# A change to a kernel

A Trainium2 kernel in raw Bass. Each change is traced through the code before it is run; then its result is given, and at the end why.

## The inputs

From the reference program:

~~~python
D_MODEL = 1024
BATCH = 1
SEQ = 256
DEPTH = 1
HEAD_DIM = 128
H_DELTA = D_MODEL // HEAD_DIM
DK_DELTA = HEAD_DIM
DV_DELTA = HEAD_DIM
CONV_WIDTH = 4
CHUNK = 64
H_DIFF = D_MODEL // HEAD_DIM
DH_DIFF = HEAD_DIM // 2
DV_DIFF = HEAD_DIM
Q_BLOCK = 128
N_BUCKETS = 32
MAX_DISTANCE = 128
N_EXPERTS = 32
TOP_K = 4
D_FF = D_MODEL
SWIGLU_LIMIT = 7.0
SWIGLU_ALPHA = 1.702
EXPERT_BLOCK = 256
EPS = 1e-6
W_DELTA_QK = H_DELTA * DK_DELTA
W_DELTA_V = H_DELTA * DV_DELTA
W_DIFF_QK = H_DIFF * 2 * DH_DIFF
W_DIFF_V = H_DIFF * DV_DIFF
CONV_CH = 2 * W_DELTA_QK + W_DELTA_V
IN_SPLITS = (W_DELTA_QK, W_DELTA_QK, W_DELTA_V, W_DELTA_V, H_DELTA, H_DELTA,
             W_DIFF_QK, W_DIFF_QK, W_DIFF_V, D_MODEL, D_MODEL)
D_IN = sum(IN_SPLITS)
kernel_name = 'hybrid_gdn_diffattn_moe_block'
_drawn_inputs = setup_inputs
def setup_inputs(seed: int = 0) -> dict:
    key = jax.random.key(seed)
    ks = jax.random.split(key, 24)
    def nrm(k, shape, scale):
        return scale * jax.random.normal(k, shape, jnp.float32)
    dt = jnp.exp(jax.random.uniform(ks[5], (DEPTH, H_DELTA), jnp.float32, math.log(1e-3), math.log(1e-1)))
    return {
        'x': nrm(ks[0], (BATCH, SEQ, D_MODEL), 1.0),
        'g_mix': 1.0 + nrm(ks[1], (DEPTH, D_MODEL), 0.02),
        'w_in': nrm(ks[2], (DEPTH, D_MODEL, D_IN), D_MODEL ** -0.5),
        'b_gate': nrm(ks[3], (DEPTH, 2, D_MODEL), 0.1),
        'conv_w': nrm(ks[4], (DEPTH, CONV_WIDTH, CONV_CH), CONV_WIDTH ** -0.5),
        'a_log': jnp.log(jax.random.uniform(ks[6], (DEPTH, H_DELTA), jnp.float32, 1.0, 16.0)),
        'dt_bias': dt + jnp.log(-jnp.expm1(-dt)),
        'g_delta_out': 1.0 + nrm(ks[7], (DEPTH, DV_DELTA), 0.02),
        'q_norm': 1.0 + nrm(ks[8], (DEPTH, DH_DIFF), 0.02),
        'k_norm': 1.0 + nrm(ks[9], (DEPTH, DH_DIFF), 0.02),
        'lambda_q1': nrm(ks[10], (DEPTH, DH_DIFF), 0.1),
        'lambda_k1': nrm(ks[11], (DEPTH, DH_DIFF), 0.1),
        'lambda_q2': nrm(ks[12], (DEPTH, DH_DIFF), 0.1),
        'lambda_k2': nrm(ks[13], (DEPTH, DH_DIFF), 0.1),
        'g_subln': 1.0 + nrm(ks[14], (DEPTH, DV_DIFF), 0.02),
        'rel_bias': nrm(ks[15], (N_BUCKETS, H_DIFF), 0.5),
        'w_o': nrm(ks[16], (DEPTH, D_MODEL, D_MODEL), D_MODEL ** -0.5),
        'g_ffn': 1.0 + nrm(ks[17], (DEPTH, D_MODEL), 0.02),
        'w_router': nrm(ks[18], (DEPTH, D_MODEL, N_EXPERTS), D_MODEL ** -0.5),
        'b_router': nrm(ks[19], (DEPTH, N_EXPERTS), 0.01),
        'w_up': nrm(ks[20], (DEPTH, N_EXPERTS, D_MODEL, 2 * D_FF), D_MODEL ** -0.5),
        'b_up': nrm(ks[21], (DEPTH, N_EXPERTS, 2 * D_FF), 0.02),
        'w_down': nrm(ks[22], (DEPTH, N_EXPERTS, D_FF, D_MODEL), D_FF ** -0.5),
        'b_down': nrm(ks[23], (DEPTH, N_EXPERTS, D_MODEL), 0.02),
    }
def setup_inputs(seed=0):
    import zlib
    import numpy as np
    out = dict(_drawn_inputs(seed))
    spreads = {}
    factors = {'lambda_q1': 5.385, 'b_up': 5.65, 'b_down': 6.483, 'g_delta_out': 3.145}
    for name, (base, spread) in spreads.items():
        noise = np.random.default_rng([zlib.crc32(name.encode()), seed]).standard_normal(out[name].shape)
        drawn = base * np.exp(spread * noise) if base else spread * noise
        out[name] = __import__('jax').numpy.asarray(drawn.astype(out[name].dtype))
    for name, factor in factors.items():
        out[name] = (out[name] * factor).astype(out[name].dtype)
    return out
~~~

## The kernel

This version passes the check below. Parts that the changes do not touch are left out, as marked.

~~~python
import math
from contextlib import ExitStack
import concourse.bass as bass
import numpy as np
from concourse import mybir
F32 = mybir.dt.float32
BF16 = mybir.dt.bfloat16
I32 = mybir.dt.int32
U32 = mybir.dt.uint32
ALU = mybir.AluOpType
ACT = mybir.ActivationFunctionType
AX_X = mybir.AxisListType.X
P = 128
EPS = 1e-6
LAM_INIT = 0.8 - 0.6 * math.exp(-0.3 * 0)
LIMIT = 7.0
ALPHA = 1.702
MAX_DISTANCE = 128
TOP_K = 4
SLOTS = 64
FUTURE = -1e30
def bucket_ranges(n_buckets, seq):
    exact = n_buckets // 2
    n = np.arange(seq)
    nf = np.maximum(n, 1).astype(np.float32)
    far = exact + (np.log(nf / exact) / math.log(MAX_DISTANCE / exact) * (n_buckets - exact)).astype(np.int32)
    b = np.where(n < exact, n, np.minimum(far, n_buckets - 1))
    return [(int(n[b == i].min()), int(n[b == i].max())) for i in range(n_buckets)]
def block_kernel(nc, x, g_mix, w_in, b_gate, conv_w, a_log, dt_bias, g_delta_out, q_norm, k_norm,
                 lambda_q1, lambda_k1, lambda_q2, lambda_k2, g_subln, rel_bias, w_o, g_ffn,
                 w_router, b_router, w_up, b_up, w_down, b_down, out):
    _, T, D = x.shape
    NB = T // P
    KC = D // P
    H = D // P
    E = w_router.shape[2]
    F = w_down.shape[2]
    NBUCK = rel_bias.shape[0]
    assert NB == 2 and KC == 8 and F == D and E == 32
    C_Q, C_K, C_V, C_Z, C_BA = 0, D, 2 * D, 3 * D, 4 * D
    C_QD = 4 * D + 2 * H
    C_KD, C_VD, C_GA, C_GB = C_QD + D, C_QD + 2 * D, C_QD + 3 * D, C_QD + 4 * D
    GROUPS = [C_K, C_Q, C_V, C_QD, C_KD, C_VD, C_Z, C_GA, C_GB]
    NPIECE = 2 * len(GROUPS)
    QD, KD, VD, Z, GA, GB = range(6)
    def w_place(n):
        return 7 + n % 3
    RING = [0, 1, 2, 3, 4, 5, 6, 9, 7, 8]
    NSLOT = len(RING)
    SLABS = 6 * E
    per_slot = [(SLABS - i + NSLOT - 1) // NSLOT for i in range(NSLOT)]
    items_b = []
    for g in (QD, KD, VD, Z, GA):
        items_b += [(g, b, n) for n in range(2) for b in range(NB)]
    items_b += [(GB, b, n) for b in range(NB) for n in range(2)]
    no_b = {it: i for i, it in enumerate(items_b)}
    after = {}
    def put(i, *its):
        after.setdefault(i, []).extend(its)
# ... lines 60 to 87 left out
        after[i].sort(key=lambda it: {"a2": 0, "a1": 2}.get(it[0], 1))
# ... lines 89 to 101 left out
    USES_A = {"kq", "kt", "vt", "n2", "y1", "y2", "y3", "yt", "s1", "o0", "ks", "qs", "o1"}
    nA = {it: i for i, it in enumerate([it for it in sched if it[0] in USES_A])}
    nB = {it: i for i, it in enumerate([it for it in sched if it[0] in ("qt", "ktd")])}
    ROOTS = ["x", "k", "qd", "kd", "oa", "od", "r0", "r1"]
    ctx = ExitStack()
    with ctx:
        ctx.enter_context(nc.allow_non_contiguous_dma(reason="small parameter vectors"))
        def sb(name, shape, dt=F32):
            return ctx.enter_context(nc.sbuf_tensor(name, shape, dt))
        def sem(name):
            return ctx.enter_context(nc.semaphore(name))
        ring = sb("ring", [P, NSLOT, 4 * D])
# ... lines 114 to 119 left out
        ident, tri, negm, gdor, gsubr = (consts[:, i, :] for i in range(5))
        bup3 = sb("bup3", [99, 2 * D], BF16)
# ... lines 122 to 130 left out
        par = sb("par", [P, 112])
        wba = sb("wba", [P, KC, 2 * H])
        sm = sb("sm", [P, 600])
        nr_i = sb("nr_i", [1, 2], I32)
        def heads_of(ap):
            return ap.rearrange("p (b h j) -> p b h j", b=NB, h=H)
        kqT = ring[:, 0, :].rearrange("p (h b s j) -> p h b s j", h=H, b=NB, s=2)
        Vp = heads_of(ring[:, 1, 0:2 * D])
        EP = heads_of(ring[:, 1, 2 * D:])
# ... lines 140 to 147 left out
        bias5 = ring[:, 4, 2 * D:].rearrange("p (h k) -> p h k", h=H)
        par_rows = ring[:, 4, 2 * D:2 * D + P]
        rows2 = ring[0:19, 4, 2 * D + P:2 * D + 2 * P]
        lamrow = ring[:, 4, 2 * D + 2 * P:2 * D + 4 * P].rearrange("p (i d) -> p i d", i=4)
        rowbuf = ring[0:8, 4, 2 * D + 4 * P:2 * D + 4 * P + 416]
        raw = ring[:, 5, 0:768].rearrange("p (i t) -> p i t", i=3)
        acc = ring[:, 5, 768:1536].rearrange("p (i t) -> p i t", i=3)
        sg = ring[:, 5, 1536:2304].rearrange("p (i t) -> p i t", i=3)
        sqb = ring[:, 5, 2304:3328].rearrange("p (i t) -> p i t", i=4)
        atq = ring[:, 5, 0:2 * D].rearrange("p (h t) -> p h t", h=H)
        atk = ring[:, 5, 2 * D:].rearrange("p (h t) -> p h t", h=H)
        bup_f = ring[0:97, 6, 0:2 * D]
        bup_t = ring[0:97, 6, 2 * D:3 * D].bitcast(BF16)
        M32 = ring[0:64, 6, 0:D].rearrange("p (c r) -> p c r", c=32)
        Tc = ring[0:64, 6, D:2 * D].rearrange("p (r s) -> p r s", r=32)
        Tc_f = ring[0:64, 6, D:2 * D]
        tmp32 = ring[0:64, 6, 2 * D:3 * D]
        lgt = [ring[:, 6, 768 * i:768 * (i + 1)].rearrange("p (m k) -> p m k", m=2) for i in range(2)]
        aw = [ring[:, 6, 1536 + 384 * i:1536 + 384 * (i + 1)] for i in range(2)]
# ... lines 167 to 171 left out
        OD = xn
        kdt = buf_b[:, :].rearrange("p (b d) -> p b d", b=NB)
        OA = kdt
# ... lines 175 to 180 left out
        pb = ctx.enter_context(nc.psum_tensor("pb", [P, 8, 512], F32))
# ... lines 182 to 186 left out
        r_dram = nc.dram_tensor("t5_rows", [8, P, 384], F32)
        m_dram = nc.dram_tensor("m_blocks", [64, 1024], F32)
        t_dram = nc.dram_tensor("t_blocks", [64, 1024], F32)
        at = [0]
        def small(n=16):
            at[0] += n
            return sm[:, at[0] - n:at[0]]
        def small_bh():
            return small(16).rearrange("p (b h) -> p b h", b=2)
# ... lines 196 to 201 left out
        maxc, nrnd = small(1), small(1)
# ... lines 203 to 205 left out
        gmix_c, gffn_c, qkn_c = par[:, 96:104], par[:, 104:112], small(1)
        kn_c = small(1)
# ... lines 208 to 214 left out
        GT = moe2[:, 1536:1792]
# ... lines 216 to 228 left out
        x1T = hT
        xgt = hT[:, 0:2, :].rearrange("p c t -> p (c t)")
        idx_u = idx8.bitcast(U32)
        s_x = [sem(f"x_loaded_{b}") for b in range(NB)]
        s_par, s_small, s_lamld, s_rbld, s_wba = sem("params_loaded"), sem("small_loaded"), sem("lambdas_loaded"), sem("rel_bias_loaded"), sem("wba_loaded")
        s_rows = sem("gain_rows_loaded")
        s_piece = [sem(f"w_piece_loaded_{i}") for i in range(3)]
        s_used = sem("w_pieces_used")
        s_pool, s_dve, s_act = sem("pool_chain"), sem("dve_chain"), sem("act_chain")
        s_ident, s_const = sem("identity_built"), sem("constants_built")
        s_bupld, s_bup, s_bgst = sem("b_up_loaded"), sem("b_up_split"), sem("gate_bias_terms_placed")
        s_t5st, s_t5 = sem("t5_rows_stored"), sem("t5_bias_loaded")
        s_ss, s_xn, s_tr, s_hT = sem("row_squares"), sem("rows_normalised"), sem("transposes_done"), sem("hT_blocks_ready")
        s_ptr, s_parc = sem("params_transposed"), sem("params_ready")
        s_pj, s_pjf = sem("projections_done"), sem("projections_taken")
        s_conv, s_sig, s_silu = sem("conv_done"), sem("conv_sigmoid_done"), sem("silu_done")
# ... lines 245 to 280 left out
        def w_piece(n):
            if n < NPIECE:
                c = GROUPS[n // 2] + 512 * (n % 2)
                return win[:, c:c + 512].rearrange("(k p) n -> p k n", p=P)
            return w_o[0][:, 512 * (n - NPIECE):512 * (n - NPIECE) + 512].rearrange("(k p) n -> p k n", p=P)
        def piece_at(n):
            return ring[:, w_place(n), :].rearrange("p (k n) -> p k n", n=512)
        def piece_count(n):
            return 16 * (n // 3 + 1)
        def slot(s):
            return ring[:, RING[s % NSLOT], :]
        def slab_count(r, s):
            return r * (16 * per_slot[s % NSLOT]) + 16 * (s // NSLOT + 1)
        @block.sync
        def _(sp):
            def slab(s):
                e, j = s // 6, s % 6
                if j < 4:
                    return w_up[0, e][j * 2 * P:(j + 1) * 2 * P, :].rearrange("(p c) n -> p (c n)", c=2)
                return w_down[0, e][(j - 4) * 4 * P:(j - 3) * 4 * P, :].rearrange("(p c) n -> p (c n)", c=4)
            def consumed(r, s):
                e, j = s // 6, s % 6
                if j == 3:
                    sp.wait_ge(s_up, r * E + e + 1)
                elif j == 5:
                    sp.wait_ge(s_dn, r * E + e + 1)
                else:
                    sp.wait_ge(s_sused, r * (4 * E) + 4 * e + (1, 2, 3, 0, 4)[j])
            def load(s):
                sp.dma_start(slot(s), slab(s)).then_inc(s_slab[s % NSLOT], 16)
            for b in range(NB):
                sp.dma_start(xt[:, b, :], x[0, b * P:(b + 1) * P, :]).then_inc(s_x[b], 16)
            for n in range(NPIECE + 2):
                if n >= 3:
                    sp.wait_ge(s_used, n - 2)
                if n == 8:
                    sp.wait_ge(s_psAf, nA[("kq", 1, 1)] + 1)
# ... lines 318 to 323 left out
                    sp.dma_start(ring[0:64, 6, 0:D], m_dram.ap()).then_inc(s_m32, 16)
                sp.dma_start(piece_at(n), w_piece(n)).then_inc(s_piece[n % 3], 16)
                if n == 10:
                    sp.wait_ge(s_tc, 1)
# ... lines 328 to 334 left out
            def front_dead(i):
                if RING[i] == 0:
                    sp.wait_ge(s_psAf, nA[("o1",)] + 1)
                elif RING[i] in (4, 5):
                    sp.wait_ge(s_ode, H)
                elif RING[i] == 6:
                    sp.wait_ge(s_gm, 24 - 4 * 3)
                elif RING[i] == 3:
                    sp.wait_ge(s_oar, 1)
                    sp.wait_ge(s_ode, H)
                elif RING[i] >= 7:
                    sp.wait_ge(s_used, {9: 18, 7: 19, 8: 20}[RING[i]])
# ... lines 347 to 367 left out
        def _(pool):
            n = [0]
            def link(ins):
                n[0] += 1
                ins.then_inc(s_pool, 1)
                pool.wait_ge(s_pool, n[0])
            link(pool.memset(ident, 0.0))
            pool.affine_select(out=ident, in_=ident, compare_op=ALU.not_equal, fill=1.0, base=0, pattern=[[-1, P]], channel_multiplier=1).then_inc(s_ident, 1)
            for i in range(3):
                pool.dma_start(bup_f[32 * i:32 * i + 32, :], b_up[0]).then_inc(s_bupld, 16)
            pool.dma_start(bup_f[96:97, :], b_gate.rearrange("a g d -> a (g d)")).then_inc(s_bupld, 16)
            pool.dma_start(gdor, g_delta_out[0:1, :].to_broadcast([P, P])).then_inc(s_rows, 16)
            pool.dma_start(gsubr, g_subln[0:1, :].to_broadcast([P, P])).then_inc(s_rows, 16)
            pool.wait_ge(s_ident, 1)
            pool.memset(tri, 1.0)
            pool.memset(negm, 0.0)
            pool.memset(ones[:, :], 1.0)
            pool.memset(ones_b[:, :], 1.0)
            pool.memset(seleye[:, :], 0.0)
# ... lines 387 to 390 left out
            for i in range(3):
                v = seleye[32 * i:32 * i + 32, :].rearrange("p (r e) -> p r e", e=32)
                link(pool.affine_select(out=v, in_=v, compare_op=ALU.not_equal, fill=1.0, base=0, pattern=[[0, 5], [-1, 32]], channel_multiplier=1))
            pool.iota(iota_s[:, :], [[0, 2], [1, SLOTS]], base=1, channel_multiplier=0, allow_small_or_imprecise_dtypes=True)
            link(pool.iota(iota_e[:, :], [[1, E]], base=0, channel_multiplier=0, allow_small_or_imprecise_dtypes=True))
            pool.sem_inc(s_const, 1)
            pool.wait_ge(s_rbld, 16)
            pool.memset(rowbuf[:, T:384], FUTURE)
            for i, (lo, hi) in enumerate(bucket_ranges(NBUCK, T)):
                ins = pool.tensor_copy(rowbuf[:, T - 1 - hi:T - lo], rowbuf[:, 384 + i:385 + i].to_broadcast([8, hi - lo + 1]))
            link(ins)
            pool.dma_start(r_dram.ap(), rowbuf[:, None, 0:384].to_broadcast([8, P, 384])).then_inc(s_t5st, 16)
            pool.wait_ge(s_bupld, 16 * 4)
            for i in range(3):
                link(pool.tensor_copy(bup_t, bup_f))
                pool.dma_start(bup3[96 + i:97 + i, :], bup_t[96:97, :]).then_inc(s_bgst, 16)
                link(pool.tensor_copy(bup3[32 * i:32 * i + 32, :], bup_t[32 * i:32 * i + 32, :]))
                if i < 2:
                    pool.wait_ge(s_bgst, 16 * (i + 1))
                    link(pool.tensor_tensor(bup_f, bup_f, bup_t, ALU.subtract))
            pool.wait_ge(s_bgst, 16 * 3)
            pool.wait_ge(s_rows, 32)
            link(pool.tensor_scalar(gsubr, gsubr, 1.0 - LAM_INIT, None, ALU.mult))
            pool.sem_inc(s_bup, 1)
            for b in range(NB):
                ins = pool.memset(T0[:, b], 0.0)
            link(ins)
            pool.sem_inc(s_t0z, 1)
            pool.dma_start(gffn_pairs.rearrange("p (j c) -> p j c", c=2), g_ffn[0].rearrange("(j p c) -> p j c", p=P, c=2)).then_inc(s_ml, 16)
            pool.dma_start(wrt[:, :, :], w_router[0].rearrange("(c p) e -> p c e", p=P)).then_inc(s_ml, 16)
            pool.dma_start(brow[:, :], b_router[0:1, :].to_broadcast([P, E])).then_inc(s_ml, 16)
            pool.wait_ge(s_t5st, 16)
            pool.wait_ge(s_lam, 1)
            pool.wait_ge(s_ptr, 1)
            pool.dma_start(bias5, bass.AP(r_dram, P - 1, [[383, P], [384 * P, H], [1, T]])).then_inc(s_t5, 16)
            link(pool.memset(Tc_f, 0.0))
# ... lines 427 to 434 left out
            for i, src in enumerate((qdt, kdt)):
                if i:
                    pool.wait_ge(s_red, 1)
                for j in range(4):
                    pool.wait_ge(s_pjf, 24 + 4 * i + j + 1)
                    _, b, n_ = items_b[4 * i + j]
                    pool.tensor_tensor(sq_c[:, b, 512 * n_:512 * n_ + 512], src[:, b, 512 * n_:512 * n_ + 512], src[:, b, 512 * n_:512 * n_ + 512], ALU.mult).then_inc(s_sqp, 1)
            for b in range(NB):
                pool.wait_ge(s_psAf, nA[(("o0",), ("o1",))[b]] + 1)
                pool.tensor_tensor(Mt[:, b], OA_h[:, b], OA_h[:, b], ALU.mult).then_inc(s_oap, 1)
            pool.wait_ge(s_gm, 4)
            for b in range(NB):
                pool.tensor_tensor(gz_h[:, b], gz_h[:, b], gdor[:, None, :].to_broadcast([P, H, P]), ALU.mult).then_inc(s_gd, 1)
            pool.wait_ge(s_mtr, 4)
            link(pool.memset(ys, 0.0))
# ... lines 450 to 453 left out
        def _(act_e):
            sc = nc.scalar
            n = [0]
            def link(ins):
                n[0] += 1
                ins.then_inc(s_act, 1)
                act_e.wait_ge(s_act, n[0])
            act_e.dma_start(par_rows[0:96, :], conv_w[0].rearrange("w (t p) -> (w t) p", p=P)).then_inc(s_par, 16)
            for at_, src in ((0, g_mix), (8, g_ffn)):
                act_e.dma_start(rows2[at_:at_ + 8, :], src[0:1].rearrange("a (t p) -> (a t) p", p=P)).then_inc(s_par, 16)
            for i, src in enumerate((q_norm, k_norm)):
                for m in range(2):
                    act_e.dma_start(rows2[16 + i:17 + i, 64 * m:64 * m + 64], src[0:1, :]).then_inc(s_par, 16)
            for b in range(NB):
                act_e.wait_ge(s_x[b], 16)
                sc.activation(xn[:, b, :], xt[:, b, :], ACT.Square, accum_out=ss[:, b:b + 1]).then_inc(s_ss, 1)
            def root(name, y, w):
                act_e.wait_ge(s_var, ROOTS.index(name) + 1)
                sc.activation(y, w, ACT.Sqrt).then_inc(s_root, 1)
            root("x", rr, rt2)
            act_e.dma_start(wba[:, :, :], win[:, C_BA:C_BA + 2 * H].rearrange("(k p) n -> p k n", p=P)).then_inc(s_wba, 16)
            act_e.dma_start(rowbuf[:, 384:384 + NBUCK], rel_bias.rearrange("b h -> h b")).then_inc(s_rbld, 16)
            act_e.dma_start(dtb, dt_bias[0:1, :].to_broadcast([P, H])).then_inc(s_small, 16)
            act_e.dma_start(alog, a_log[0:1, :].to_broadcast([P, H])).then_inc(s_small, 16)
            for i, src in enumerate((lambda_q1, lambda_k1, lambda_q2, lambda_k2)):
                act_e.dma_start(lamrow[:, i, :], src[0:1, :].to_broadcast([P, 64])).then_inc(s_lamld, 16)
            def tok2(ap):
                return ap.rearrange("p (b j) -> p b j", b=2)
            def silu_out(t):
                return vT[:, t - 16, :].rearrange("p (b j) -> p b j", b=2) if t >= 16 else kqT[:, t % 8, :, t // 8, :]
            def conv_sigmoid(t):
                act_e.wait_ge(s_conv, t + 1)
                if t >= 3:
                    act_e.wait_ge(s_silu, t - 2)
                sc.activation(sg[:, t % 3, :], acc[:, t % 3, :], ACT.Sigmoid).then_inc(s_sig, 1)
            def square(t):
                act_e.wait_ge(s_silu, t + 1)
                if t >= 4:
                    act_e.wait_ge(s_nmm, t - 3)
                sc.activation(tok2(sqb[:, t % 4, :]), silu_out(t), ACT.Square).then_inc(s_sq, 1)
            def takeA(it, dst, src=psA):
                act_e.wait_ge(s_psA, nA[it] + 1)
                sc.copy(dst, src).then_inc(s_psAf, 1)
            for it in sched:
                if it[0] == "tile":
# ... lines 499 to 551 left out
                elif it[0] == "pj" and it[2] == 1:
# ... lines 553 to 557 left out
                    if g in (QD, KD):
                        sc.copy((qdt, kdt)[g][:, b, cols], src).then_inc(s_pjf, 1)
                    elif g == VD:
                        act_e.wait_ge(s_psAf, nA[("vt", 1)] + 1)
                        sc.copy(vd[:, b, cols], src).then_inc(s_pjf, 1)
                    else:
                        i = q - no_b[(Z, 0, 0)]
                        if i >= 2:
                            act_e.wait_ge(s_gm, i - 1)
                        if g == Z:
                            sc.activation(tmpg[i % 2], src, ACT.Sigmoid)
                            if i == 0:
                                act_e.wait_ge(s_red, 2)
                            sc.copy(gz[:, b, cols], src).then_inc(s_pjf, 1)
                        else:
                            sc.activation(tmpg[i % 2], src, ACT.Sigmoid).then_inc(s_pjf, 1)
                elif it[0] == "a1":
                    h = it[1]
# ... lines 576 to 596 left out
            def mix_taken(b, n_):
                act_e.wait_ge(s_mtr, 2 * b + n_ + 1)
                sc.copy(mixT[:, 4 * n_:4 * n_ + 4, b * P:(b + 1) * P], pb[:, 6 + n_, :].rearrange("p (c t) -> p c t", c=4)).then_inc(s_mixT, 1)
# ... lines 600 to 602 left out
            def half_squares(b, n_):
                act_e.wait_ge(s_x1, 2 * b + n_ + 1)
                sc.activation(moe2[:, 512 * n_:512 * n_ + 512], xt[:, b, 512 * n_:512 * n_ + 512], ACT.Square, accum_out=ssp[:, b, n_:n_ + 1]).then_inc(s_sst, 1)
            def take_turned(b, n_):
                act_e.wait_ge(s_xtr1, 2 * b + n_ + 1)
                sc.copy(x1T[:, 4 * n_:4 * n_ + 4, b * P:(b + 1) * P], pb[:, n_, :].rearrange("p (c t) -> p c t", c=4)).then_inc(s_x1T, 1)
# ... lines 609 to 620 left out
            def take_rows(k):
                act_e.wait_ge(s_gath, k + 1)
                act_e.wait_ge(s_xtr, k)
                sc.copy(xgt, pb[:, 3, :]).then_inc(s_xgt, 1)
# ... lines 625 to 645 left out
        def _(dve):
            v = nc.vector
            n = [0]
            def link(ins):
                n[0] += 1
                ins.then_inc(s_dve, 1)
                dve.wait_ge(s_dve, n[0])
            def roots(name, y, x_, w):
                v.reciprocal(w, x_).then_inc(s_var, 1)
                dve.wait_ge(s_root, ROOTS.index(name) + 1)
                link(v.tensor_tensor(w, y, y, ALU.mult))
                link(v.tensor_tensor(w, x_, w, ALU.mult))
                link(v.tensor_scalar(w, w, -0.5, 1.5, ALU.mult, ALU.add))
                link(v.tensor_tensor(y, y, w, ALU.mult))
            dve.wait_ge(s_ss, NB)
            link(v.tensor_scalar(ss, ss, 1.0 / D, EPS, ALU.mult, ALU.add))
            roots("x", rr, ss, rt2)
            for b in range(NB):
                v.tensor_scalar(xn[:, b, :], xt[:, b, :], rr[:, b:b + 1], None, ALU.mult).then_inc(s_xn, 1)
            dve.wait_ge(s_ptr, 1)
            v.tensor_copy(par[:, 0:96], pb[:, 6, 0:96])
            v.tensor_copy(qkn_c, pb[:, 6, 144:145])
            v.tensor_copy(kn_c, pb[:, 6, 145:146])
            link(v.tensor_copy(par[:, 96:112], pb[:, 6, 128:144]))
            link(v.scalar_tensor_tensor(out=qkn_c, in0=qkn_c, scalar=math.sqrt(64), in1=kn_c, op0=ALU.mult, op1=ALU.mult))
            for i in range(4):
                b, c0 = i // 2, 4 * (i % 2)
                dve.wait_ge(s_tr, i + 1)
                v.tensor_tensor(hT[:, c0:c0 + 4, b * P:(b + 1) * P], pb[:, 2 + i, :].rearrange("p (c t) -> p c t", c=4),
                                gmix_c[:, c0:c0 + 4, None].to_broadcast([P, 4, P]), ALU.mult).then_inc(s_hT, 1)
            def silu_out(t):
                return vT[:, t - 16, :].rearrange("p (b j) -> p b j", b=2) if t >= 16 else kqT[:, t % 8, :, t // 8, :]
            def tok2(ap):
                return ap.rearrange("p (b j) -> p b j", b=2)
            def conv(t):
                dve.wait_ge(s_pjf, t + 1)
                if t >= 3:
                    dve.wait_ge(s_silu, t - 2)
                a, src = acc[:, t % 3, :], raw[:, t % 3, :]
                tap = t ^ 8 if t < 16 else t
                link(v.tensor_scalar(a, src, conv_c[:, 3, tap:tap + 1], None, ALU.mult))
                for d in (1, 2, 3):
                    ins = v.scalar_tensor_tensor(out=a[:, d:], in0=src[:, 0:T - d], scalar=conv_c[:, 3 - d, tap:tap + 1], in1=a[:, d:], op0=ALU.mult, op1=ALU.add)
                    if d < 3:
                        link(ins)
                ins.then_inc(s_conv, 1)
                dve.wait_ge(s_conv, t + 1)
            def silu(t):
                dve.wait_ge(s_sig, t + 1)
                v.tensor_tensor(silu_out(t), tok2(acc[:, t % 3, :]), tok2(sg[:, t % 3, :]), ALU.mult).then_inc(s_silu, 1)
            def takeA(it):
                dve.wait_ge(s_psA, nA[it] + 1)
            def per_head(dst, col):
                for h in range(H):
                    ins = v.tensor_scalar(dst[:, h], psA[:, h], col[:, h:h + 1], None, ALU.mult)
                ins.then_inc(s_psAf, 1)
            for it in sched:
# ... lines 703 to 706 left out
                elif it[0] == "ba":
# ... lines 708 to 719 left out
                    link(v.scalar_tensor_tensor(out=gg, in0=ba_a, scalar=0.0, in1=t2, op0=ALU.max, op1=ALU.add))
                    v.scalar_tensor_tensor(out=gg, in0=gg, scalar=-1.0, in1=alog[:, None, :].to_broadcast([P, NB, H]), op0=ALU.mult, op1=ALU.mult).then_inc(s_ug, 1)
                    dve.wait_ge(s_lam, 2)
                    link(v.tensor_tensor(lamc[:, 0:1], lamv[:, 1:2], lamv[:, 0:1], ALU.subtract))
# ... lines 724 to 783 left out
                elif it[0] in ("y1", "y3"):
                    takeA(it)
                    v.tensor_tensor(Vp[:, it[1]], Vp[:, it[1]], psA, ALU.subtract if it[0] == "y1" else ALU.add).then_inc(s_psAf, 1)
                elif it[0] == "yt":
                    takeA(it)
# ... lines 789 to 807 left out
                elif it[0] == "nk":
# ... lines 809 to 813 left out
                    for b in range(NB):
                        kv = kdt[:, b, :].rearrange("p (g d) -> p g d", d=64)
                        v.tensor_tensor(kv, kv, rk[:, 16 * b:16 * b + 16, None].to_broadcast([P, 16, 64]), ALU.mult).then_inc(s_kds, 1)
                elif it[0] == "ktd":
                    b = it[1]
                    dve.wait_ge(s_psB, nB[it] + 1)
                    v.tensor_scalar(atk[:, :, b * P:(b + 1) * P], psB, qkn_c, None, ALU.mult).then_inc(s_psBf, 1)
                elif it[0] == "osum":
                    dve.wait_ge(s_oap, 2)
# ... lines 823 to 883 left out
            def residual(b, n_):
                half_ = slice(512 * n_, 512 * n_ + 512)
                dve.wait_ge(s_wo, 2 * b + n_ + 1)
                v.tensor_tensor(xt[:, b, half_], xt[:, b, half_], pb[:, 2 + 2 * b + n_, :], ALU.add).then_inc(s_x1, 1)
            def inverse_rms(b):
                x_, y, w_ = ss[:, b:b + 1], rr[:, b:b + 1], rt2[:, b:b + 1]
                dve.wait_ge(s_sst, 2 * b + 2)
                link(v.tensor_scalar(x_, ssp[:, b, 0:1], 1.0 / D, EPS, ALU.mult, ALU.add))
                link(v.scalar_tensor_tensor(out=x_, in0=ssp[:, b, 1:2], scalar=1.0 / D, in1=x_, op0=ALU.mult, op1=ALU.add))
                v.reciprocal(w_, x_).then_inc(s_var, 1)
                dve.wait_ge(s_root, ROOTS.index(f"r{b}") + 1)
                link(v.scalar_tensor_tensor(out=w_, in0=y, scalar=x_, in1=y, op0=ALU.mult, op1=ALU.mult))
                link(v.tensor_scalar(w_, w_, -0.5, 1.5, ALU.mult, ALU.add))
                link(v.tensor_tensor(y, y, w_, ALU.mult))
            def choose(b):
                dve.wait_ge(s_lr, b + 1)
                link(v.scalar_tensor_tensor(out=lg[:, b, :], in0=pb[:, 6 + b, 0:E], scalar=rr[:, b:b + 1], in1=brow[:, :], op0=ALU.mult, op1=ALU.add))
                link(v.max(top8[:, b, :], lg[:, b, :]))
                link(v.max_index(idx_u[:, b, :], top8[:, b, :], lg[:, b, :]))
                link(v.tensor_copy(idxf[:, b, :], idx_u[:, b, :]))
                link(v.tensor_tensor(oh4[:, b], iota_e[:, None, :].to_broadcast([P, TOP_K, E]), idxf[:, b, 0:TOP_K, None].to_broadcast([P, TOP_K, E]), ALU.is_equal))
                v.tensor_reduce(chob[:, b, :], oh4[:, b].rearrange("p j e -> p e j"), AX_X, ALU.max).then_inc(s_cho, 1)
                v.tensor_scalar(t4[:, b:b + 1], top8[:, b, 0:1], -1.0, None, ALU.mult).then_inc(s_top, 1)
            def gates(b):
                dve.wait_ge(s_tex, b + 1)
                link(v.reciprocal(s4[:, b:b + 1], s4[:, b:b + 1]))
                link(v.tensor_scalar(wtop[:, b, :], wtop[:, b, :], s4[:, b:b + 1], None, ALU.mult))
                dve.wait_ge(s_cho, b + 1)
                link(v.tensor_tensor(oh4[:, b], oh4[:, b], wtop[:, b, :, None].to_broadcast([P, TOP_K, E]), ALU.mult))
                link(v.tensor_reduce(gat[:, b, :], oh4[:, b].rearrange("p j e -> p e j"), AX_X, ALU.add))
            residual(0, 0)
            residual(0, 1)
            dve.wait_ge(s_ml, 16 * 3)
            v.tensor_tensor(wrt[:, :, :], wrt[:, :, :], gffn_c[:, :, None].to_broadcast([P, KC, E]), ALU.mult).then_inc(s_wrt, 1)
            inverse_rms(0)
            residual(1, 0)
# ... lines 920 to 926 left out
            def select(col):
                for b in range(NB):
                    ins = v.tensor_scalar(sel[:, b, :], iota_s[:, 0:SLOTS], posm[:, b, col], rr[:, b:b + 1], ALU.is_equal, ALU.mult)
                ins.then_inc(s_sel, 1)
# ... lines 931 to 943 left out
            v.tensor_copy(selg[:, :, 64:64 + E], gat).then_inc(s_gpad, 1)
            v.tensor_copy(selE[:, :], seleye[:, 0:1].to_broadcast([96, SLOTS])).then_inc(s_sele, 1)
            def take_gathered():
                v.tensor_tensor(xg.rearrange("p (h j) s -> p j h s", h=2), pb[:, 3, :].rearrange("p (j h s) -> p j h s", j=4, h=2),
                                gffn_pairs.rearrange("p (h j) -> p j h", h=2)[:, :, :, None].to_broadcast([P, 4, 2, SLOTS]), ALU.mult).then_inc(s_xg, 1)
            dve.wait_ge(s_plan, 1)
            dve.wait_ge(s_sele, 1)
# ... lines 951 to 964 left out
            with dve.Fori(0, nr) as r:
                with dve.Fori(0, E) as e:
# ... lines 967 to 982 left out
                    v.scalar_tensor_tensor(out=act, in0=lin, scalar=1.0, in1=sgm, op0=ALU.add, op1=ALU.mult).then_inc(s_actv, 1)
                    v.tensor_copy(selE[:, :], seleye[:, bass.ds(k + 1, 1)].to_broadcast([96, SLOTS])).then_inc(s_sele, 1)
                    dve.wait_ge(s_xtr, k + 2)
                    take_gathered()
            dve.wait_ge(s_fin, 1)
            for b in range(NB):
                v.tensor_tensor(xt[:, b, :], xt[:, b, :], pb[:, 4 + 2 * b:6 + 2 * b, :].rearrange("p n j -> p (n j)"), ALU.add).then_inc(s_res, 1)
        @block.tensor
        def _(pe):
            mm = nc.tensor.matmul
            pe.wait_ge(s_ident, 1)
            pe.wait_ge(s_par, 16 * 7)
            nc.tensor.transpose(pb[:, 6, 0:96], par_rows[0:96, :], ident[0:96, 0:96])
            nc.tensor.transpose(pb[:, 6, 128:146], rows2[0:18, :], ident[0:18, 0:18]).then_inc(s_ptr, 1)
            for i in range(4):
                b, c0 = i // 2, 4 * (i % 2)
                pe.wait_ge(s_xn, b + 1)
                for c in range(4):
                    ins = nc.tensor.transpose(pb[:, 2 + i, c * P:(c + 1) * P], xn[:, b, (c0 + c) * P:(c0 + c + 1) * P], ident)
                ins.then_inc(s_tr, 1)
            pe.wait_ge(s_hT, 4)
            def startA(it):
                if nA[it]:
                    pe.wait_ge(s_psAf, nA[it])
            def heads(it, lhs, rhs):
                startA(it)
                for h in range(H):
                    ins = mm(psA[:, h], lhs(h), rhs(h), start=True, stop=True)
                ins.then_inc(s_psA, 1)
            for it in sched:
                if it[0] == "tile":
                    t = it[1]
                    n = t // 4
                    if t >= 2:
                        pe.wait_ge(s_pjf, t - 1)
                    pe.wait_ge(s_piece[n % 3], piece_count(n))
                    w = piece_at(n)
                    for c in range(KC):
# ... lines 1021 to 1025 left out
                elif it[0] == "pj":
# ... lines 1027 to 1029 left out
                    if hf == 0:
                        pe.wait_ge(s_pjf, 24 + q - 1)
                        pe.wait_ge(s_piece[n % 3], piece_count(n))
                        if g >= GA:
                            if q == no_b[(GA, 0, 0)]:
# ... lines 1035 to 1038 left out
                    for c in range(4 * hf, 4 * hf + 4):
                        ins = mm(pb[:, q % 2, :], hT[:, c, b * P:(b + 1) * P], piece_at(n)[:, c, :], start=(c == 0 and g < GA), stop=(c == KC - 1))
                    if hf:
                        ins.then_inc(s_pj, 1)
                        if b == 1:
                            pe.wait_ge(s_pj, 24 + q + 1)
                            pe.sem_inc(s_used, 1)
                elif it[0] == "nsum":
                    i = it[1]
# ... lines 1048 to 1050 left out
                    for b in range(NB):
                        c = 432 * (i // 8) + b * H + i % 8
                        ins = mm(pb[:, 7 - i // 8, c:c + 1], sqb[:, i % 4, b * P:(b + 1) * P], ones[:, :], start=True, stop=True)
                    ins.then_inc(s_nmm, 1)
                elif it[0] == "ba":
                    pe.wait_ge(s_wba, 16)
                    for b in range(NB):
                        for c in range(KC):
                            ins = mm(pb[:, 6, 384 + 16 * b:400 + 16 * b], hT[:, c, b * P:(b + 1) * P], wba[:, c, :], start=(c == 0), stop=(c == KC - 1))
                    ins.then_inc(s_bap, 1)
                elif it[0] == "gc":
                    pe.wait_ge(s_ug, 1)
                    pe.wait_ge(s_const, 1)
                    for b in range(NB):
                        ins = mm(pb[:, 6, 416 + 8 * b:424 + 8 * b], tri, gg[:, b, :], start=True, stop=True)
                    ins.then_inc(s_gcp, 1)
                elif it[0] == "gr":
                    pe.wait_ge(s_gc, 1)
                    for b in range(NB):
                        for h in range(H):
                            ins = nc.tensor.transpose(psG[:, b * H + h], gc[:, b, h:h + 1].to_broadcast([P, P]), ident)
                    ins.then_inc(s_grow, 1)
                elif it[0] == "kq":
# ... lines 1074 to 1150 left out
                elif it[0] == "a3":
# ... lines 1152 to 1160 left out
                    mm(pb[:, 7, o_ + P:o_ + 2 * P], aT[h % 2][:, 1], val[1], start=False, stop=True)
                    mm(pb[:, 7, o_:o_ + P], aT[h % 2][:, 2], val[0], start=True, stop=True).then_inc(s_od, 1)
            def mix_turn(b, n_):
                pe.wait_ge(s_mix, 2 * b + n_ + 1)
                if b:
                    pe.wait_ge(s_mixT, n_ + 1)
                else:
                    pe.wait_ge(s_ode, H)
                for c in range(4):
                    ins = nc.tensor.transpose(pb[:, 6 + n_, c * P:(c + 1) * P], OD[:, b, 512 * n_ + c * P:512 * n_ + (c + 1) * P], ident)
                ins.then_inc(s_mtr, 1)
            def w_o_half(b, n_):
                if b == 0:
                    pe.wait_ge(s_piece[(NPIECE + n_) % 3], piece_count(NPIECE + n_))
                if n_ == 0:
                    pe.wait_ge(s_mixT, 2 * b + 2)
                for c in range(KC):
                    ins = mm(pb[:, 2 + 2 * b + n_, :], mixT[:, c, b * P:(b + 1) * P], piece_at(NPIECE + n_)[:, c, :], start=(c == 0), stop=(c == KC - 1))
                ins.then_inc(s_wo, 1)
            def turn(b, n_):
                pe.wait_ge(s_x1, 2 * b + n_ + 1)
                if b:
                    pe.wait_ge(s_x1T, n_ + 1)
                for c in range(4):
                    ins = nc.tensor.transpose(pb[:, n_, c * P:(c + 1) * P], xt[:, b, 512 * n_ + c * P:512 * n_ + (c + 1) * P], ident)
                ins.then_inc(s_xtr1, 1)
            def route(b, n_):
                if b and n_:
                    pe.wait_ge(s_xTl, 1)
                else:
                    pe.wait_ge(s_x1T, 2 * b + n_ + 1)
                for c in range(4 * n_, 4 * n_ + 4):
                    ins = mm(pb[:, 6 + b, 0:E], x1T[:, c, b * P:(b + 1) * P], wrt[:, c, :], start=(c == 0), stop=(c == KC - 1))
                if n_:
                    ins.then_inc(s_lr, 1)
# ... lines 1196 to 1221 left out
            mm(pb[:, 0, 128:160], ones_b[:, :], chob[:, 0, :], start=True, stop=False)
            mm(pb[:, 0, 128:160], ones_b[:, :], chob[:, 1, :], start=False, stop=True).then_inc(s_cs, 1)
            pe.wait_ge(s_bdn, 32)
            pe.wait_ge(s_zero, 1)
            zero_l = ys[32:64, 0:64].bitcast(BF16)
            zero_r = ys[32:64, 0:256].bitcast(BF16)
            def open_sums(b):
                for n_ in range(2):
                    mm(pb[:, 4 + 2 * b + n_, :], zero_l, zero_r, start=True, stop=True, skip_group_check=True)
            def gather():
                for b in range(NB):
                    for n_ in range(2):
                        ins = mm(pb[64 * n_:64 * n_ + 64, 3, :], sel[:, b, :], xt[:, b, 512 * n_:512 * n_ + 512], start=(b == 0), stop=(b == NB - 1), skip_group_check=True)
                ins.then_inc(s_gath, 1)
            def turn_rows():
                for j in range(4):
                    ins = nc.tensor.transpose(pb[:, 3, j * P:(j + 1) * P], xgt[:, 2 * P * (j // 2) + j % 2:2 * P * (j // 2) + 2 * P:2], ident)
                ins.then_inc(s_xtr, 1)
            def combine():
                for b in range(NB):
                    for n_ in range(2):
                        rows = slice(64 * n_, 64 * n_ + 64)
                        ins = mm(pb[:, 4 + 2 * b + n_, :], GT[rows, b * P:(b + 1) * P], ys[rows, :], start=False, stop=True, skip_group_check=True)
                return ins
# ... lines 1246 to 1309 left out
_INS = ["x", "g_mix", "w_in", "b_gate", "conv_w", "a_log", "dt_bias", "g_delta_out", "q_norm", "k_norm",
        "lambda_q1", "lambda_k1", "lambda_q2", "lambda_k2", "g_subln", "rel_bias", "w_o", "g_ffn",
        "w_router", "b_router", "w_up", "b_up", "w_down", "b_down"]
def kernel(**inputs):
# ... lines 1314 to 1317 left out
    for name in _INS:
        a = np.ascontiguousarray(inputs[name])
        arrays[f"in_{name}_dram"] = a
        args.append(nc.dram_tensor(f"in_{name}_dram", a.shape, mybir.dt.from_np(a.dtype), kind="ExternalInput").ap())
    o = nc.dram_tensor("out_dram", inputs["x"].shape, F32, kind="ExternalOutput").ap()
# ... lines 1323 to 1326 left out
~~~

## The check

Each version is built for the chip and then run in the instruction-level simulator with its race detector on. The run must end, and the outputs must be finite and agree with the reference within bounds. A version can fail by a data race, a semaphore race, a deadlock, NaN or inf, wrong values, a read of memory that it has not written, or a refusal by the build. The simulator fills memory that was never written with NaN and refuses most reads of bytes that still belong to an earlier tile.

## Change 1, to the kernel above

~~~diff
--- before.py
+++ after.py
@@ -49,6 +49,7 @@
     NSLOT = len(RING)
     SLABS = 6 * E
     per_slot = [(SLABS - i + NSLOT - 1) // NSLOT for i in range(NSLOT)]
+    WARM = 20
     items_b = []
     for g in (QD, KD, VD, Z, GA):
         items_b += [(g, b, n) for n in range(2) for b in range(NB)]
@@ -156,8 +157,9 @@
         sqb = ring[:, 5, 2304:3328].rearrange("p (i t) -> p i t", i=4)
         atq = ring[:, 5, 0:2 * D].rearrange("p (h t) -> p h t", h=H)
         atk = ring[:, 5, 2 * D:].rearrange("p (h t) -> p h t", h=H)
-        bup_f = ring[0:97, 6, 0:2 * D]
-        bup_t = ring[0:97, 6, 2 * D:3 * D].bitcast(BF16)
+        NBU = 2 * D // 4
+        bup_f = ring[:, 6, 0:NBU + 2 * D // P]
+        bup_t = [ring[:, 6, 768 + 384 * i:768 + 384 * i + (NBU + 2 * D // P) // 2].bitcast(BF16) for i in range(3)]
         M32 = ring[0:64, 6, 0:D].rearrange("p (c r) -> p c r", c=32)
         Tc = ring[0:64, 6, D:2 * D].rearrange("p (r s) -> p r s", r=32)
         Tc_f = ring[0:64, 6, D:2 * D]
@@ -232,6 +234,7 @@
         s_x = [sem(f"x_loaded_{b}") for b in range(NB)]
         s_par, s_small, s_lamld, s_rbld, s_wba = sem("params_loaded"), sem("small_loaded"), sem("lambdas_loaded"), sem("rel_bias_loaded"), sem("wba_loaded")
         s_rows = sem("gain_rows_loaded")
+        s_gmx, s_gmt = sem("g_mix_loaded"), sem("g_mix_transposed")
         s_piece = [sem(f"w_piece_loaded_{i}") for i in range(3)]
         s_used = sem("w_pieces_used")
         s_pool, s_dve, s_act = sem("pool_chain"), sem("dve_chain"), sem("act_chain")
@@ -308,6 +311,7 @@
                     sp.wait_ge(s_sused, r * (4 * E) + 4 * e + (1, 2, 3, 0, 4)[j])
             def load(s):
                 sp.dma_start(slot(s), slab(s)).then_inc(s_slab[s % NSLOT], 16)
+            sp.dma_start(rows2[0:8, :], g_mix[0:1].rearrange("a (t p) -> (a t) p", p=P)).then_inc(s_gmx, 16)
             for b in range(NB):
                 sp.dma_start(xt[:, b, :], x[0, b * P:(b + 1) * P, :]).then_inc(s_x[b], 16)
             for n in range(NPIECE + 2):
@@ -373,11 +377,6 @@
                 pool.wait_ge(s_pool, n[0])
             link(pool.memset(ident, 0.0))
             pool.affine_select(out=ident, in_=ident, compare_op=ALU.not_equal, fill=1.0, base=0, pattern=[[-1, P]], channel_multiplier=1).then_inc(s_ident, 1)
-            for i in range(3):
-                pool.dma_start(bup_f[32 * i:32 * i + 32, :], b_up[0]).then_inc(s_bupld, 16)
-            pool.dma_start(bup_f[96:97, :], b_gate.rearrange("a g d -> a (g d)")).then_inc(s_bupld, 16)
-            pool.dma_start(gdor, g_delta_out[0:1, :].to_broadcast([P, P])).then_inc(s_rows, 16)
-            pool.dma_start(gsubr, g_subln[0:1, :].to_broadcast([P, P])).then_inc(s_rows, 16)
             pool.wait_ge(s_ident, 1)
             pool.memset(tri, 1.0)
             pool.memset(negm, 0.0)
@@ -400,15 +399,19 @@
                 ins = pool.tensor_copy(rowbuf[:, T - 1 - hi:T - lo], rowbuf[:, 384 + i:385 + i].to_broadcast([8, hi - lo + 1]))
             link(ins)
             pool.dma_start(r_dram.ap(), rowbuf[:, None, 0:384].to_broadcast([8, P, 384])).then_inc(s_t5st, 16)
-            pool.wait_ge(s_bupld, 16 * 4)
+            pool.wait_ge(s_piece[0], 16)
+            pool.dma_start(bup_f[:, 0:NBU], b_up[0].rearrange("e (q f) -> (e q) f", q=4)).then_inc(s_bupld, 16)
+            pool.dma_start(bup_f[:, NBU:], b_gate.rearrange("a g (p f) -> (a g p) f", p=P // 2)).then_inc(s_bupld, 16)
+            pool.dma_start(gdor, g_delta_out[0:1, :].to_broadcast([P, P])).then_inc(s_rows, 16)
+            pool.dma_start(gsubr, g_subln[0:1, :].to_broadcast([P, P])).then_inc(s_rows, 16)
+            pool.wait_ge(s_bupld, 16 * 2)
             for i in range(3):
-                link(pool.tensor_copy(bup_t, bup_f))
-                pool.dma_start(bup3[96 + i:97 + i, :], bup_t[96:97, :]).then_inc(s_bgst, 16)
-                link(pool.tensor_copy(bup3[32 * i:32 * i + 32, :], bup_t[32 * i:32 * i + 32, :]))
+                link(pool.tensor_copy(bup_t[i], bup_f))
+                pool.dma_start(bup3[32 * i:32 * i + 32, :].rearrange("e (q f) -> e q f", q=4), bup_t[i][:, 0:NBU]).then_inc(s_bgst, 16)
+                pool.dma_start(bup3[96 + i:97 + i, :].rearrange("a (p f) -> a p f", p=P), bup_t[i][:, NBU:]).then_inc(s_bgst, 16)
                 if i < 2:
-                    pool.wait_ge(s_bgst, 16 * (i + 1))
-                    link(pool.tensor_tensor(bup_f, bup_f, bup_t, ALU.subtract))
-            pool.wait_ge(s_bgst, 16 * 3)
+                    link(pool.tensor_tensor(bup_f, bup_f, bup_t[i], ALU.subtract))
+            pool.wait_ge(s_bgst, 16 * 6)
             pool.wait_ge(s_rows, 32)
             link(pool.tensor_scalar(gsubr, gsubr, 1.0 - LAM_INIT, None, ALU.mult))
             pool.sem_inc(s_bup, 1)
@@ -459,11 +462,12 @@
                 ins.then_inc(s_act, 1)
                 act_e.wait_ge(s_act, n[0])
             act_e.dma_start(par_rows[0:96, :], conv_w[0].rearrange("w (t p) -> (w t) p", p=P)).then_inc(s_par, 16)
-            for at_, src in ((0, g_mix), (8, g_ffn)):
-                act_e.dma_start(rows2[at_:at_ + 8, :], src[0:1].rearrange("a (t p) -> (a t) p", p=P)).then_inc(s_par, 16)
+            act_e.dma_start(rows2[8:16, :], g_ffn[0:1].rearrange("a (t p) -> (a t) p", p=P)).then_inc(s_par, 16)
             for i, src in enumerate((q_norm, k_norm)):
                 for m in range(2):
                     act_e.dma_start(rows2[16 + i:17 + i, 64 * m:64 * m + 64], src[0:1, :]).then_inc(s_par, 16)
+            act_e.wait_ge(s_ident, 1)
+            sc.activation(maxc, ident[:, 0:1], ACT.Sqrt)
             for b in range(NB):
                 act_e.wait_ge(s_x[b], 16)
                 sc.activation(xn[:, b, :], xt[:, b, :], ACT.Square, accum_out=ss[:, b:b + 1]).then_inc(s_ss, 1)
@@ -471,6 +475,7 @@
                 act_e.wait_ge(s_var, ROOTS.index(name) + 1)
                 sc.activation(y, w, ACT.Sqrt).then_inc(s_root, 1)
             root("x", rr, rt2)
+            act_e.wait_ge(s_piece[0], 16)
             act_e.dma_start(wba[:, :, :], win[:, C_BA:C_BA + 2 * H].rearrange("(k p) n -> p k n", p=P)).then_inc(s_wba, 16)
             act_e.dma_start(rowbuf[:, 384:384 + NBUCK], rel_bias.rearrange("b h -> h b")).then_inc(s_rbld, 16)
             act_e.dma_start(dtb, dt_bias[0:1, :].to_broadcast([P, H])).then_inc(s_small, 16)
@@ -662,17 +667,20 @@
             roots("x", rr, ss, rt2)
             for b in range(NB):
                 v.tensor_scalar(xn[:, b, :], xt[:, b, :], rr[:, b:b + 1], None, ALU.mult).then_inc(s_xn, 1)
-            dve.wait_ge(s_ptr, 1)
-            v.tensor_copy(par[:, 0:96], pb[:, 6, 0:96])
-            v.tensor_copy(qkn_c, pb[:, 6, 144:145])
-            v.tensor_copy(kn_c, pb[:, 6, 145:146])
-            link(v.tensor_copy(par[:, 96:112], pb[:, 6, 128:144]))
-            link(v.scalar_tensor_tensor(out=qkn_c, in0=qkn_c, scalar=math.sqrt(64), in1=kn_c, op0=ALU.mult, op1=ALU.mult))
+            dve.wait_ge(s_gmt, 1)
+            link(v.tensor_copy(gmix_c, pb[:, 7, 0:8]))
             for i in range(4):
                 b, c0 = i // 2, 4 * (i % 2)
                 dve.wait_ge(s_tr, i + 1)
                 v.tensor_tensor(hT[:, c0:c0 + 4, b * P:(b + 1) * P], pb[:, 2 + i, :].rearrange("p (c t) -> p c t", c=4),
                                 gmix_c[:, c0:c0 + 4, None].to_broadcast([P, 4, P]), ALU.mult).then_inc(s_hT, 1)
+            dve.wait_ge(s_ptr, 1)
+            v.tensor_copy(par[:, 0:96], pb[:, 6, 0:96])
+            v.tensor_copy(qkn_c, pb[:, 6, 144:145])
+            v.tensor_copy(kn_c, pb[:, 6, 145:146])
+            link(v.tensor_copy(gffn_c, pb[:, 6, 136:144]))
+            dve.sem_inc(s_parc, 1)
+            link(v.scalar_tensor_tensor(out=qkn_c, in0=qkn_c, scalar=math.sqrt(64), in1=kn_c, op0=ALU.mult, op1=ALU.mult))
             def silu_out(t):
                 return vT[:, t - 16, :].rearrange("p (b j) -> p b j", b=2) if t >= 16 else kqT[:, t % 8, :, t // 8, :]
             def tok2(ap):
@@ -991,15 +999,19 @@
         def _(pe):
             mm = nc.tensor.matmul
             pe.wait_ge(s_ident, 1)
-            pe.wait_ge(s_par, 16 * 7)
-            nc.tensor.transpose(pb[:, 6, 0:96], par_rows[0:96, :], ident[0:96, 0:96])
-            nc.tensor.transpose(pb[:, 6, 128:146], rows2[0:18, :], ident[0:18, 0:18]).then_inc(s_ptr, 1)
+            for _ in range(WARM):
+                mm(pb[:, 0, 0:P], ident, ident, start=True, stop=True)
+            pe.wait_ge(s_gmx, 16)
+            nc.tensor.transpose(pb[:, 7, 0:8], rows2[0:8, :], ident[0:8, 0:8]).then_inc(s_gmt, 1)
             for i in range(4):
                 b, c0 = i // 2, 4 * (i % 2)
                 pe.wait_ge(s_xn, b + 1)
                 for c in range(4):
                     ins = nc.tensor.transpose(pb[:, 2 + i, c * P:(c + 1) * P], xn[:, b, (c0 + c) * P:(c0 + c + 1) * P], ident)
                 ins.then_inc(s_tr, 1)
+            pe.wait_ge(s_par, 16 * 6)
+            nc.tensor.transpose(pb[:, 6, 0:96], par_rows[0:96, :], ident[0:96, 0:96])
+            nc.tensor.transpose(pb[:, 6, 128:146], rows2[0:18, :], ident[0:18, 0:18]).then_inc(s_ptr, 1)
             pe.wait_ge(s_hT, 4)
             def startA(it):
                 if nA[it]:
@@ -1054,6 +1066,7 @@
                     ins.then_inc(s_nmm, 1)
                 elif it[0] == "ba":
                     pe.wait_ge(s_wba, 16)
+                    pe.wait_ge(s_parc, 1)
                     for b in range(NB):
                         for c in range(KC):
                             ins = mm(pb[:, 6, 384 + 16 * b:400 + 16 * b], hT[:, c, b * P:(b + 1) * P], wba[:, c, :], start=(c == 0), stop=(c == KC - 1))
~~~

### Trace

1. Hunks in order.
- `WARM = 20`.
- `bup_f` becomes all 128 partitions of ring slot 6, columns 0:528. `bup_t` becomes three bf16 tiles in slot 6.
- New semaphores `s_gmx`, `s_gmt`.
- SP: the `g_mix` load into `rows2[0:8]` comes first.
- Pool: four early loads are removed and re-issued after `s_piece[0]`. The `b_up` split is rewritten with two DMAs per part, and the `s_bgst` target becomes 96.
- ACT: one fewer parameter DMA, a dummy Sqrt into `maxc`, and a wait on `s_piece[0]`.
- DVE: `gmix_c` is copied from bank 7 first, the other parameters after `hT`, then `s_parc` is incremented.
- PE: 20 warm matmuls in bank 0, the `g_mix` transpose in bank 7, and the parameter transposes after the `xn` ones. `ba` waits on `s_parc`.

2. Layout of `bup_f`. `NBU = 2*1024//4 = 512` and `2*D//P = 16`, so the columns are 0:528. The three `bup_t` start at 768, 1152 and 1536. Each takes 264 fp32 words, which is 528 bf16, so they end at 1032, 1416 and 1800. None overlaps another or `bup_f`, and the slot has 4096 words.

3. Loads. `b_up[0]` is [32, 2048]; `"e (q f) -> (e q) f"` with q=4 gives [128, 512], matching `bup_f[:, 0:NBU]`. `b_gate` is [1, 2, 1024]; with p=64, f is 16, which gives [128, 16], matching `bup_f[:, NBU:]`. Every element is written before the first `tensor_copy`, since two DMAs give 32 and `pool.wait_ge(s_bupld, 16 * 2)` needs both complete. No unwritten read arises.

4. Does the data land in the right place in `bup3`? Source partition 4e+q, column f goes to row e, column 512q+f: walking [32, 4, 512] against [128, 512] in order, element (e, q, f) pairs with partition 4e+q. For the gate row, partition p, column f goes to 16p+f, and p = 64g+pp gives 1024g+16pp+f, the flat order. The first element, a middle one (partition 64 holds g=1, column 1024) and the last (127·16+15 = 2047) agree. The values match the old ones.

5. Are those DMAs legal? Destination `bup3[32i:32i+32]` has partitions in dim 0 alone, with later steps inside the row. The source has partitions in dim 0 too. The Trainium skill's SBUF page says partitions come from dim 0 alone; a source regrouped as (e q) would have broken that, and this form does not. The ranks differ, [32,4,512] against [128,512] and [1,128,16] against [128,16], with equal element counts (65536 and 2048). The skill does not say that the builder demands equal shapes. This remains an unknown of the builder and counts as residual risk. Both sides are bf16, so there is no cast.

6. Loop by hand. i=0: the copy to `bup_t[0]` is linked, so it has completed before both DMAs read it. `bup_f -= bup_t[0]` is linked and writes only `bup_f`, which no DMA reads. i=1 uses `bup_t[1]`, so no earlier tile is overwritten while its DMA is in flight; that is what the removed per-trip `s_bgst` wait guarded. i=2 makes the last copy and two DMAs. Six DMAs make 96, and `pool.wait_ge(s_bgst, 16 * 6)` is the full count. `s_bup` follows. Later writers of slot 6: Pool's own `memset(Tc_f)` comes after that wait. SP's `M32` load already overlaid the old `bup_f`; its waits are partly left out. Its columns 0:1024 were part of the old `bup_f`, whose last use ended just before `s_bup`, and nothing printed moves bup use beyond `s_bup`.

7. `s_piece[0] >= 16` on Pool and ACT: could another increment meet it? Piece 0 supplies 16; the next on that semaphore is piece 3, behind `sp.wait_ge(s_used, 1)`. PE increments that only after waiting `piece_count(0) = 16`. So 16 means piece 0 has landed. No cycle forms either: SP issues pieces 0, 1 and 2 with no wait.

8. Pool waits `s_rbld`, which ACT now issues after `s_piece[0]`; ACT's earlier needs are `s_ident`, `s_x` and the DVE root. Pool raises `s_ident` before any of these. `gdor` and `gsubr` are used after `s_rows >= 32`, both loads being counted.

9. Parameter loads: `conv_w` 1, `g_ffn` 1, norms 4, which is 6; `pe.wait_ge(s_par, 16 * 6)` matches. The transpose of `rows2[0:18]` also reads rows 0:8, covered by PE's earlier `s_gmx` wait of 16. `rows2[0:8]` has its own writer and no second one before Pool's `bias5` load, which waits on `s_ptr`.

10. Dummy Sqrt: `ident[:, 0:1]` is ready through `s_ident`, its values are 0 and 1, and the result is finite. `maxc` has no printed earlier reader. A later writer of `maxc` on another engine comes after DVE's `s_ss` wait, and ScalarE's queue is strict FIFO, so the Square's increment follows the Sqrt.

11. PE start. Warm matmuls write `pb[:, 0, 0:128]`, nobody reads them, and later matmuls into bank 0 follow on the same engine. The Trainium skill's PSUM page says PSUM writes land in issue order. fp32 128×128 is legal. `for _ in range(WARM)` only rebinds a local name.

12. Bank 7: the [8,128] transpose gives [128, 8]. DVE reads it after `s_gmt`. The next printed writer is `nsum` with i<8, in columns 0 to 15. PE gets there after `pe.wait_ge(s_hT, 4)`, and DVE raises `s_hT` after the linked `gmix_c` copy. Ordered.

13. Bank 6 is the sharp one: the parameter copies now run after `hT`, so PE's `s_hT` wait no longer covers them. Which PE writes could meet DVE's reads? `ba` at 384.. is in the same bank and now has `pe.wait_ge(s_parc, 1)`. `nsum` i≥8 (bank 6, columns 432+) needs the squares of SiLU outputs, which come from `conv`, issued on DVE after the linked `gffn_c` copy. `gc` needs `s_ug`, after `ba`. The early tile matmuls' banks are partly left out; the prior code already let them start right after `s_hT`.

14. Does `s_parc` mean the reads are done? `link(v.tensor_copy(gffn_c, ...))` waits for completion before `dve.sem_inc`; the three earlier copies are ahead in VectorE's FIFO. `s_parc` was already declared; no other printed line touches it.

15. Indices: `gmix_c` is par 96:104 from `g_mix` columns 0:8. `gffn_c` is 104:112 from 136:144, that is 128 plus rows 8:16. `qkn_c` and `kn_c` stay at 144 and 145. `conv_c` is written before the first `conv`, behind the link.

16. Cycle check: DVE needs `s_gmt`, then `s_tr` 1 to 4, then `s_ptr`. PE issues them in that order, waiting only on `s_ident`, `s_gmx`, `s_xn` and `s_par`, then `s_hT`, which DVE raises before waiting for `s_ptr`. No loop.

17. Weighing: no fault found. The riskiest new access is DVE's late read of bank 6 beside `ba`, closed by `pe.wait_ge(s_parc, 1)`. The residual doubt is the unequal DMA shapes and the unprinted lines. The forecast is a pass.

Verdict before the run: it passes the check (chance of passing: 83 in 100).

### Result

The version passed the check. It also gave the right result on a Trainium2 chip.

## Why change 1 passed

A near version failed with a data race:

~~~text
RaceCondition: Single-core race (core 0)
READ(sm) without proper synchronization with prior op WRITE(sm) which is DVE instruction #15, but this READ is only synchronized with DVE instructions through #9.
Prior Instruction I-1931 : DVE TensorCopy out=[dt.float32@sm_set+570:[[600, 128], [1, 1]]] in=[dt.float32@pb_set+3216:[[4096, 128], [1, 1]]] 
[cut]
~~~

From that version to this one:

~~~diff
--- before.py
+++ after.py
@@ -50,5 +50,5 @@
     SLABS = 6 * E
     per_slot = [(SLABS - i + NSLOT - 1) // NSLOT for i in range(NSLOT)]
-    WARM = 30
+    WARM = 20
     items_b = []
     for g in (QD, KD, VD, Z, GA):
@@ -679,5 +679,5 @@
             v.tensor_copy(qkn_c, pb[:, 6, 144:145])
             v.tensor_copy(kn_c, pb[:, 6, 145:146])
-            v.tensor_copy(gffn_c, pb[:, 6, 136:144])
+            link(v.tensor_copy(gffn_c, pb[:, 6, 136:144]))
             dve.sem_inc(s_parc, 1)
             link(v.scalar_tensor_tensor(out=qkn_c, in0=qkn_c, scalar=math.sqrt(64), in1=kn_c, op0=ALU.mult, op1=ALU.mult))
@@ -1067,4 +1067,5 @@
                 elif it[0] == "ba":
                     pe.wait_ge(s_wba, 16)
+                    pe.wait_ge(s_parc, 1)
                     for b in range(NB):
                         for c in range(KC):
~~~

The weak place is the parameter block that moved behind the `hT` loop on DVE. Its copies end with `link(v.tensor_copy(gffn_c, pb[:, 6, 136:144]))`, and the next DVE instruction reads `qkn_c` and `kn_c`, which the two copies just before it wrote into `sm`. The `link` increments `s_dve` at completion and waits for it, so the copies have landed before `scalar_tensor_tensor` reads them and before `dve.sem_inc(s_parc, 1)`.

The near version had a bare `v.tensor_copy(gffn_c, ...)`. Its message names a DVE TensorCopy from `pb` into column 570 of `sm`, read while the reader was synchronized only through DVE #9. The reader's line is cut, but the count gives it: on DVE, #9 is the linked copy into `gmix_c` and #15 is the copy into `qkn_c` (3216 is bank 6, column 144), so the reader is the `scalar_tensor_tensor`, whose last semaphore wait on DVE's own work was that of #9. The rule is in the message and in the Trainium skill's VectorE page: DVE order does not make a same-engine read after a write safe; a semaphore does. Before the change, the linked copy of `par[:, 96:112]` stood in that place.

The near version also lacked `pe.wait_ge(s_parc, 1)` before `ba`, which keeps PE's writes to bank 6 behind DVE's reads of that bank. The message does not show that hazard; no run of a version lacking only that wait is shown.

The trace in hindsight. The forecast was right. Steps 13 and 14 close the late reads of bank 6 with `pe.wait_ge(s_parc, 1)` and the `link` before `dve.sem_inc`. The fault that the near run met, the DVE read of `qkn_c` and `kn_c` right after their copies, has no step of its own; step 14 quotes the closing `link` but only for `s_parc`. Recounted: 528 columns, tiles ending at 1032, 1416 and 1800, 32, 96 and 6 × 16 hold.

Step 6 is loose in "whose last use ended just before `s_bup`": after the last `bup_t` copy the old code still waited for `s_bgst` and `s_rows` and scaled `gsubr`. The order that the step rests on, last use before `s_bup`, holds.

Steps 6 and 13 lean on left-out lines. The pass settles step 5's doubt about unequal DMA shapes for this build.

To carry over. When a block of small DVE copies is moved or split, check that the last copy before a DVE instruction that reads their results still carries a semaphore wait, and that a PE write to the PSUM bank they read still waits for them.
